# A change to a kernel

A Trainium2 kernel in Tile. Each change is traced through the code before it is run; then its result is given, and at the end why.

## The inputs

From the reference program:

~~~python
D_MODEL = 1024
BATCH = 1
SEQ = 256
DEPTH = 4
N_MIXERS = 3
N_RET_LAYERS = (DEPTH + 2) // 3
N_CONV_LAYERS = (DEPTH + 1) // 3
N_ATTN_LAYERS = DEPTH // 3
RET_QK_DIM = 256
RET_HEADS = D_MODEL // RET_QK_DIM
RET_V_DIM = 2 * RET_QK_DIM
RET_CHUNK = 128
RET_ROPE_BASE = 10000.0
RET_QK_WIDTH = RET_HEADS * RET_QK_DIM
RET_V_WIDTH = RET_HEADS * RET_V_DIM
RET_IN_WIDTH = 2 * RET_QK_WIDTH + 2 * RET_V_WIDTH
CONV_WIDTH = 31
CONV_PAD = (CONV_WIDTH - 1) // 2
ATTN_HEAD_DIM = 64
ATTN_HEADS = D_MODEL // ATTN_HEAD_DIM
DILATION_GROUPS = ((128, 1), (512, 4), (2048, 16))
N_ATTN_GROUPS = len(DILATION_GROUPS)
ATTN_IN_WIDTH = N_ATTN_GROUPS * 3 * ATTN_HEADS * ATTN_HEAD_DIM
ROPE_THETA = 500000.0
ROT_DIM = ATTN_HEAD_DIM // 4
FFN_HIDDEN = -(-8 * D_MODEL // (3 * 256)) * 256
RMS_EPS = 1e-6
LN_EPS = 1e-5
MASK_VALUE = -1e30
DEPTH_2 = 2
N_META = 16
EPS = 1e-6
A_HEADS = 4
A_WIDTH = D_MODEL
A_HEAD_DIM = A_WIDTH // A_HEADS
A_CHUNK = 64
B_WIDTH = D_MODEL
B_BLOCKS = 8
def setup_inputs(seed=0):
    out = dict(first_inputs(seed))
    for name, value in second_inputs(seed + 1).items():
        if name != "x":
            out[name + "_2"] = value
    return out
def setup_inputs(seed=0):
    import zlib
    import numpy as np
    out = dict(_drawn_inputs(seed))
    spreads = {}
    factors = {'mlstm_norm_2': 4.501,
     'lru_conv_b_2': 8.0,
     'lru_b_r_2': 200.0,
     'lru_b_i_2': 64.0,
     'c_lambda_2': 8.0,
     'c_subln_2': 20.739,
     'norm_mlp_2': 2.836,
     'lru_w_r_2': 3.277}
    for name, (base, spread) in spreads.items():
        noise = np.random.default_rng([zlib.crc32(name.encode()), seed]).standard_normal(out[name].shape)
        drawn = base * np.exp(spread * noise) if base else spread * noise
        out[name] = __import__('jax').numpy.asarray(drawn.astype(out[name].dtype))
    for name, factor in factors.items():
        out[name] = (out[name] * factor).astype(out[name].dtype)
    return out
~~~

## The kernel

This version passes the check below. Parts that the changes do not touch are left out, as marked.

~~~python
import math
from collections import deque
from contextlib import ExitStack, contextmanager
import numpy as np
import concourse.bacc as bacc
import concourse.bass as bass
import concourse.tile as tile
from concourse import mybir
from concourse.bass_utils import run_bass_kernel_spmd
F32 = mybir.dt.float32
F32R = mybir.dt.float32r
BF16 = mybir.dt.bfloat16
# ... lines 13 to 17 left out
S = 256
NM = 16
T2 = S + NM
FF = 2816
NU = FF // 128
EPS = 1e-6
# ... lines 24 to 45 left out
TOK1 = [(0, 128), (128, 128)]
TOK2 = [(0, 128), (128, 128), (256, 16)]
# ... lines 48 to 95 left out
class Times:
# ... lines 97 to 99 left out
    def span(ap):
        steps = [list(d) for d in ap.ap]
        o = ap.offset % steps[0][0] if steps[0][0] else ap.offset
        return o, o + sum((n - 1) * st for st, n in steps[1:] if st > 0) + 1
# ... lines 104 to 114 left out
class Engine:
# ... lines 116 to 120 left out
    def cost(self, name, out, ins, args):
# ... lines 122 to 127 left out
        if self.kind == "s":
# ... lines 129 to 131 left out
            if tab is not None and tab != self.table:
# ... lines 133 to 136 left out
    def __getattr__(self, name):
        f = getattr(self.engine, name)
        def call(*args, **kw):
# ... lines 140 to 144 left out
            ins = [x for x in ap if not any(x is o for o in outs)]
# ... lines 146 to 156 left out
class Kern:
    def __init__(self, nc, tc, ctx, ap, stop_after=None):
# ... lines 159 to 167 left out
        self.psp = P("ps", 1, space=PSUM)
# ... lines 169 to 184 left out
        self.feeder = None
# ... lines 186 to 194 left out
    def _advance(self, q):
        nc = self.nc
        while self.n_dma < self.nq // 2 and self.n_dma * 2 <= q + self.PD:
# ... lines 198 to 201 left out
        while self.n_split < self.nq and self.n_split <= q + self.PS:
# ... lines 203 to 209 left out
            if i % 2:
                self.raw.pop(i // 2)
            self.n_split += 1
    def blk(self, name, layer, r0, c0, n=1):
        q, pos = divmod(self.nblk, 8)
        assert pos + n <= 8
        if pos == 0:
            if self.nblk != self.hold:
                self._advance(q)
            self.q_hi.pop(q - 2, None)
            self.q_lo.pop(q - 2, None)
# ... lines 221 to 245 left out
    def w(self, *aps):
        return max([self.times.read(x.t if isinstance(x, Bank) else x) for x in aps]) + 0.05 - self.now
# ... lines 248 to 267 left out
    def bank(self):
        while not self.free:
# ... lines 270 to 275 left out
    def need(self, n, keep=None):
        while len(self.free) < n + (0 if self.idle else self.keep if keep is None else keep):
            yield 0.3
        yield max(self.bank_free.get(b, 0.0) for b in list(self.free)[:n]) - self.now
        while len(self.free) < n:
            yield 0.3
        return [self.bank() for _ in range(n)]
    def lock(self, name, most=1):
        while self.locks.get(name, 0) >= most:
# ... lines 285 to 288 left out
    def spawn(self, gen, after=0.0):
        item = [gen, self.now + after]
        self.bg.append(item)
        return item
# ... lines 293 to 308 left out
    def until(self, cond):
        n = 0
        while not cond():
# ... lines 312 to 320 left out
    def setup(self):
# ... lines 322 to 329 left out
        self.R = cp.tile([128, T2], F32, name="R")
# ... lines 331 to 383 left out
        self.ve.tensor_scalar(d, zc, 1.0, -2.0, ALU.mult, ALU.add)
        self.ve.reciprocal(d, d)
        self.ve.tensor_tensor(zc, zc, d, ALU.mult)
        p = self.log1p_series(zc, sh, "dl", 8)
        self.ve.tensor_tensor(ln, ln, p, ALU.subtract)
        self.ve.tensor_tensor(ln, ln, big, ALU.mult)
        self.lg = self.cp.tile(sh, F32, name="lg")
        self.ve.tensor_tensor(self.lg, p, ln, ALU.add)
    def decay_tables(self, j, dp):
        nc = self.nc
        for h in range(4):
            f = self.lg[:, 8 * j + h:8 * j + h + 1]
            b = self.lg[:, 8 * j + 4 + h:8 * j + 5 + h]
# ... lines 397 to 407 stand in the diff
                self.mm(ps[:n, tt:tt + 1], s[:, t0:t0 + n], self.onesD if w is None else w,
                        i == 0 and tt == 0, i == len(srcs) - 1)
    def rms_root(self, tiles, eps, ps):
        nc = self.nc
        nt = len(tiles)
        ms = self.small([128, 3], "ms")
        rs = self.small([128, 3], "rs")
        if nt == 3:
            self.gp.memset(ms[:, 2:3], 1.0)
            self.ve.tensor_scalar(ms[:, 0:2], ps[:, 0:2], eps, None, ALU.add)
            self.ve.tensor_scalar(ms[:NM, 2:3], ps[:NM, 2:3], eps, None, ALU.add)
        else:
            self.ve.tensor_scalar(ms[:, 0:2], ps[:, 0:2], eps, None, ALU.add)
        self.gp.tensor_tensor(rs[:, :nt], ms[:, :nt], self.half[:, :nt], ALU.pow)
        return ms, rs
    def bcast(self, rs, tiles, ps, o=0):
        for tt, (t0, n) in enumerate(tiles):
            self.mm(ps[:, o + t0:o + t0 + n], rs[:n, tt:tt + 1].to_broadcast([n, 128]), self.ident[:n, :n],
                    tt == 0, True)
    def prenorm_chunk(self, c, src, gain, T, perm):
        nc = self.nc
        view = (lambda a: a.rearrange("p (j i a) -> p j i a", j=4, i=4)) if perm else (lambda a: a)
        h, l = view(self.xh[:, c, :T]), view(self.xl[:, c, :T])
        g = self.vec(gain, c)
        self.ve.tensor_scalar(h, src, g, None, ALU.mult)
        if perm:
            for j in range(4):
                self.ve.scalar_tensor_tensor(out=l[:, j], in0=src[:, j], scalar=g, in1=h[:, j].bitcast(F32),
                                               op0=ALU.mult, op1=ALU.subtract)
        else:
            self.ve.scalar_tensor_tensor(out=l, in0=src, scalar=g, in1=h.bitcast(F32),
                                           op0=ALU.mult, op1=ALU.subtract)
        if c == 0:
            self.acc = self.bk.tile([128, T2], F32, name="acc", tag="acc")
            self.sc.activation(view(self.acc[:, :T]), src, AF.Square)
        else:
            sq = self.bk.tile([128, T2], F32, name="sq", tag="sq", bufs=2)
# ... lines 445 to 463 stand in the diff
    def xk(self, k, T):
        return self.xh[:, k, :T], self.xl[:, k, :T]
    def xtok(self, k, t0, n):
        return self.xh[:, k, t0:t0 + n], self.xl[:, k, t0:t0 + n]
    def view1(self, c, perm):
        v = self.X[:, c, NM:]
        return v.rearrange("p (a i j) -> p j i a", i=4, j=4) if perm else v
    def kouter(self, T, outs, key, afterk):
        for k in range(KD):
            self.feed(2)
            if k == 0:
                ws = []
                xh, xl = self.xk(0, T)
                for n, (b, o, first) in enumerate(outs):
                    w = self.blk(*key(0, n))
                    ws.append(w)
                    self.mm(b[:, o:o + T], w[0], xh, first, False)
                    self.mm(b[:, o:o + T], w[1], xh, False, False)
                for n, (b, o, first) in enumerate(outs):
                    self.mm(b[:, o:o + T], ws[n][0], xl, False, False)
            else:
                for n, (b, o, first) in enumerate(outs):
                    self.mmB(b[:, o:o + T], self.blk(*key(k, n)), self.xk(k, T), False, k == KD - 1)
    def splitp(self, src, T=T2):
        hh = self.hidp.tile([128, T], F32R, name="hh", tag="hh")
        hl = self.hidp.tile([128, T], F32R, name="hl", tag="hl")
        self.ve.tensor_copy(hh, src)
        self.ve.tensor_tensor(hl, src, hh.bitcast(F32), ALU.subtract)
        return hh, hl
# ... lines 493 to 515 left out
    def post_chunk(self, c):
# ... lines 517 to 525 left out
        if self.p_bias is None:
# ... lines 527 to 530 left out
        acc = self.p_acc
        if c0 == 0:
            self.p_acc = sq
        elif c0 == 2:
            self.gp.tensor_tensor(acc, acc, sq, ALU.add)
        elif c0 == 4:
            self.ve.tensor_tensor(acc, acc, sq, ALU.add)
            self.ve.tensor_tensor(acc[:, 0], acc[:, 0], acc[:, 1], ALU.add)
        elif c0 == 6:
            self.ve.tensor_tensor(acc[:, 0], acc[:, 0], sq[:, 0], ALU.add)
        else:
            self.p_srcs = [acc[:, 0], sq[:, 0]]
# ... lines 543 to 551 left out
    def post_copy(self, c0, n, m, on_vector):
        nc = self.nc
        for j in range(n):
            g = self.vec(self.p_gain, c0 + j)
            dst, src = self.mt[:, c0 + j], m[:, j]
            bias = None if self.p_bias is None else self.bg_out[:, c0 + j:c0 + j + 1]
            if j >= n - on_vector:
                if bias is None:
# ... lines 560 to 562 left out
            elif bias is None:
# ... lines 564 to 566 left out
    def boundary(self, perm, gain2, perm2=False, full=False):
        nc = self.nc
        T = T2 if full else S
        self.drain()
        ps = self.bank()
        self.rms_stat(self.p_srcs, TOK1, ps)
        self.warm(self.WARM[0])
        _, rs = self.rms_root(TOK1, EPS, ps)
        self.bcast(rs, TOK1, ps)
        self.warm(self.WARM[1])
        def scale(c):
            tmp = self.bk1.tile([128, S], F32, name="ptmp", tag="ptmp", bufs=3)
            self.ve.tensor_tensor(tmp, self.mt[:, c], ps[:, :S], ALU.mult)
# ... lines 580 to 582 left out
        def feed():
            scale(0)
            for c in range(KD):
# ... lines 586 to 588 left out
                self.prenorm_chunk(c, src, gain2, T, perm2)
                if c == 0:
                    scale(1)
                if c == KD - 1:
                    self.rel(ps)
                yield
        self.feeder = feed()
# ... lines 596 to 598 left out
    def feed(self, n=1):
        for _ in range(n):
            if self.feeder is not None and next(self.feeder, True):
                self.feeder = None
# ... lines 603 to 611 left out
        if i < 3:
            self.boundary(False, f"n{i + 1}0", perm2=(i + 1) % 3 == 2)
        else:
            self.boundary(False, "mix0", full=True)
    def retention(self, i, j):
        nc = self.nc
        st = {}
        rcs = self.const("rcs").rearrange("p (a t) -> p a t", a=2)
        self.Dm = self.w1.tile([128, 4, 2, S], F32, name="Dm")
        dp = self.wk.tile([128, 2, 2, S], F32, name="dp", tag="vg0")
        nc.sync.dma_start(out=dp, in_=self.ap["c_dp"].rearrange("p (a m t) -> p a m t", a=2, m=2))
        rt = self.w1.tile([128, 2, S], F32, name="rt", tag="rt")
        def w_qk(k, h, w, c):
# ... lines 625 to 631 stand in the diff
        for a in range(2):
            self.ve.tensor_tensor(rt[:, a], rcs[:, a], self.R[:, :S], ALU.mult)
        rs = self.rs
        def rope(h, w, b):
            p = b[:, :2 * S].rearrange("p (a t) -> p a t", a=2)
            t1 = self.w1.tile([128, 2, S], F32, name="t1", tag="t1")
            t2 = self.w1.tile([128, 2, S], F32, name="t2", tag="t2")
            for a, t in ((0, t1), (1, t2)):
                self.ve.tensor_tensor(t, p, rt[:, a:a + 1].to_broadcast([128, 2, S]), ALU.mult)
            self.rel(b)
            o = self.wk.tile([128, 2, S], F32, name="qk", tag=f"qk{w}")
            self.ve.tensor_tensor(o[:, 0], t1[:, 0], t2[:, 1], ALU.subtract)
            self.ve.tensor_tensor(o[:, 1], t1[:, 1], t2[:, 0], ALU.add)
            st[h, w] = o
# ... lines 646 to 652 left out
                rope(h, w, p)
        def project_vg(h):
            for w in range(2):
                o = self.wk.tile([128, 2, 512], F32, name="vg", tag=f"vg{w}")
                p = [self.bank() for _ in range(2)]
                for k in range(KD):
                    b = self.blk("ret_w_in", j, k * 128, 2048 + w * 2048 + h * 512, 4)
                    for tt, (t0, n) in enumerate(TOK1):
                        self.mmA(p[tt], b, self.xtok(k, t0, n), k == 0, k == KD - 1)
                for tt in range(2):
                    self.sc.activation(o[:, tt], p[tt].t, AF.Silu if w else AF.Copy, scale=rs[:, tt:tt + 1])
                    self.rel(p[tt])
                st[h, 2 + w] = o
# ... lines 666 to 703 stand in the diff
                tp, = yield from self.need(1)
                for c in range(2):
                    for nt in range(2):
                        self.tr(tp[:, c * S + nt * 128:c * S + nt * 128 + 128],
                                y[:, nt, (2 * half + c) * 128:(2 * half + c) * 128 + 128], self.ident)
# ... lines 709 to 731 stand in the diff
        for k in range(12):
            self.until(lambda: k in yk)
            for c in range(KD):
                self.out_mm(c, self.blk("ret_w_out", j, k * 128, c * 128), yk[k], k == 0, False)
            used[0] += 1
        self.until(lambda: 15 in yk)
        self.post_begin(f"n{i}1", 4)
        for c in range(KD):
            for k in range(12, 16):
                self.out_mm(c, self.blk("ret_w_out", j, k * 128, c * 128), yk[k], False, k == 15)
            self.post_chunk(c)
    def ffn(self, i):
        nc = self.nc
        hid = {}
        def evac(u, b):
            yield from self.wait_R()
            yield from self.lock("evac", 3)
            t = self.wk.tile([128, 2, S], F32, name="t1", tag="t1", bufs=3)
# ... lines 750 to 758 stand in the diff
            self.unlock("evac")
# ... lines 760 to 766 stand in the diff
            self.spawn(evac(u, B[u]))
        def unit(u):
            p = self.bank()
            for g in range(2):
                for k in range(KD):
                    self.mmB(p[:, g * S:(g + 1) * S], self.blk(*w_in(k, u, g)), self.xk(k, S), k == 0, k == KD - 1)
            self.spawn(evac(u, p))
        def out(u, c, last=False):
            self.out_mm(c, self.blk("ffn_w_out", i, u * 128, c * 128), hid[u], u == 0, last)
        nout = 0
        unit(4)
        self.out_alloc()
        for u in range(5, NU):
# ... lines 780 to 785 left out
        while nout < NU - 3:
# ... lines 787 to 797 left out
    def conv(self, i, j):
# ... lines 799 to 809 left out
        def evac(c, b):
# ... lines 811 to 814 left out
            self.ve.tensor_tensor(t, pv, self.R[:, None, :S].to_broadcast([128, 2, S]), ALU.mult)
            self.rel(b)
            sg = self.wk.tile([128, S], F32, name="sg", tag="sg")
            self.sc.activation(sg, t[:, 1], AF.Sigmoid, bias=self.vec("cb_in", 8 + c))
            yield 1.0
            self.ve.scalar_tensor_tensor(out=U[:, c, 15:15 + S], in0=t[:, 0], scalar=self.vec("cb_in", c), in1=sg,
# ... lines 821 to 825 left out
        def taps(c):
# ... lines 827 to 833 left out
            acc = self.wk.tile([128, S], F32, name="cacc", tag="cacc", bufs=3)
# ... lines 835 to 839 left out
            for n in range(max(len(pe), n_dv)):
                if 1 <= n < len(pe):
                    self.mm(b[:, :S], dg.pop(pe[n - 1]), U[:, c, pe[n - 1]:pe[n - 1] + S], n == 1, False)
# ... lines 843 to 852 left out
                if n < len(po):
                    k = po[n]
                    if n == 0:
                        self.sc.activation(acc, U[:, c, k:k + S], AF.Copy, scale=w(k))
                    else:
                        pr = self.wk.tile([128, S], F32, name="cpr", tag="cpr", bufs=3)
                        self.sc.activation(pr, U[:, c, k:k + S], AF.Copy, scale=w(k))
                        self.gp.tensor_tensor(acc, acc, pr, ALU.add)
                yield 0.45
            self.mm(b[:, :S], dg.pop(pe[-1]), U[:, c, pe[-1]:pe[-1] + S], False, True)
# ... lines 863 to 865 left out
            self.ve.tensor_tensor(cv[:, c], cv[:, c], acc, ALU.add)
            done.add(c)
        def stats():
            while not {0, 1} <= done:
                yield 0.5
            b, = yield from self.need(1)
            self.rms_stat([cv[:, 0], cv[:, 1]], TOK1, b, self.ones256)
# ... lines 873 to 875 left out
            self.bcast(mu, TOK1, b)
# ... lines 877 to 882 left out
            for c in range(KD):
                while c not in done:
# ... lines 885 to 897 left out
            self.rms_stat([a1, cv[:, KD - 1]], TOK1, b)
            yield 0.1
            self.rms_stat([a2, sq], TOK1, Shift(b, 2))
            m = self.small([128, 4], "lnm")
            self.ve.tensor_copy(m, b[:, :4])
            q = self.small([128, 2], "lnq")
            self.ve.tensor_tensor(q, m[:, 0:2], m[:, 0:2], ALU.mult)
            self.ve.scalar_tensor_tensor(out=q, in0=m[:, 2:4], scalar=LN_EPS, in1=q, op0=ALU.add, op1=ALU.subtract)
            rs = self.small([128, 2], "lnr")
            self.gp.tensor_tensor(rs, q, self.half[:, :2], ALU.pow)
            nm = self.small([128, 2], "lnn")
            self.ve.scalar_tensor_tensor(out=nm, in0=m[:, 0:2], scalar=-1.0, in1=rs, op0=ALU.mult, op1=ALU.mult)
            yield 1.2
            self.bcast(rs, TOK1, b)
            self.bcast(nm, TOK1, b, S)
            ln["b"] = b
# ... lines 914 to 920 stand in the diff
            self.spawn(evac(c, B[c]))
        self.spawn(stats())
        for c in range(4, KD):
            p = self.bank()
            for g in range(2):
                for k in range(KD):
                    self.mmB(p[:, g * S:(g + 1) * S], self.blk(*w_in(k, c, g)), self.xk(k, S), k == 0, k == KD - 1)
            self.spawn(evac(c, p))
        self.drain()
        b = ln["b"]
        yk = []
        self.out_alloc()
        self.post_begin(f"n{i}1", 3, "cb_out")
        def act(c):
# ... lines 935 to 937 left out
            s = self.wk.tile([128, S], F32, name="sg", tag="sg")
# ... lines 939 to 948 left out
        self.rel(b)
        for c in range(KD):
            for k in range(5, KD):
                self.out_mm(c, self.blk("conv_w_out", j, k * 128, c * 128), yk[k], False, k == KD - 1)
            self.post_chunk(c)
    def attention(self, i, j):
        nc = self.nc
        W = 1024
        def col(g, w, c):
            return g * 3 * W + w * W + c
        def vtile(b):
            return self.wk.tile([128, 2, 3, 512], F32, name="av", tag="av", bufs=2)
        acs = self.const("acs").rearrange("p (a t) -> p a t", a=2)
# ... lines 962 to 968 stand in the diff
                w = self.blk("attn_w_in", j, k * 128, col(g, 2, 0), 4)
                for tt, (t0, n) in enumerate(TOK1):
                    self.mmA(B[g, tt], w, self.xtok(k, t0, n), k == 0, k == KD - 1)
        self.until(lambda: self.Rok)
        rs = self.rs
        qt = self.w1.tile([128, 2, S], F32, name="qt", tag="rt")
        kt = acs
        for g in range(3):
            for tt in range(2):
                self.sc.activation(v[0][:, tt, g], B[g, tt].t, AF.Copy, scale=rs[:, tt:tt + 1])
                self.rel(B[g, tt])
        self.ve.tensor_tensor(kt, acs, self.R[:, None, :S].to_broadcast([128, 2, S]), ALU.mult)
        self.ve.tensor_scalar(qt, kt, -0.125, None, ALU.mult)
        st = {}
        def project_v(b):
            v[b] = vtile(b)
            for g in range(3):
                p = [self.bank() for _ in range(2)]
                for k in range(KD):
                    w = self.blk("attn_w_in", j, k * 128, col(g, 2, 512 * b), 4)
                    for tt, (t0, n) in enumerate(TOK1):
                        self.mmA(p[tt], w, self.xtok(k, t0, n), k == 0, k == KD - 1)
                for tt in range(2):
                    self.sc.activation(v[b][:, tt, g], p[tt].t, AF.Copy, scale=rs[:, tt:tt + 1])
                    self.rel(p[tt])
        def project_qk(c):
            for g in range(3):
# ... lines 996 to 1003 left out
                self.ve.stream_shuffle(sh.rearrange("p a t -> p (a t)"), p[:, :2 * S], SHUF)
                for w, tab in ((0, qt), (1, kt)):
                    self.ve.tensor_tensor(o[:, w], p[:, w * S:(w + 1) * S], tab[:, 0], ALU.mult)
                self.rel(p)
                for w, tab in ((0, qt), (1, kt)):
                    self.ve.tensor_tensor(sh[:, w], sh[:, w], tab[:, 1], ALU.mult)
                self.ve.tensor_tensor(o, o, sh, ALU.add)
                st[c, g] = o
        yk = {}
        def core(c):
            qk = [st.pop((c, g)) for g in range(3)]
            vb = v[c // 4]
            pts = {}
# ... lines 1017 to 1083 stand in the diff
        self.out_alloc()
        for k in range(KD - 2):
            self.until(lambda: k in yk)
            for c in range(KD):
                self.out_mm(c, self.blk("attn_w_out", j, k * 128, c * 128), yk[k], k == 0, False)
        self.post_begin(f"n{i}1", 2)
        for c in range(KD):
            for k in (KD - 2, KD - 1):
                self.until(lambda: k in yk)
                self.out_mm(c, self.blk("attn_w_out", j, k * 128, c * 128), yk[k], False, k == KD - 1)
            self.post_chunk(c)
    def res_add(self, c, p, gain=None):
        nc = self.nc
        self.ve.tensor_tensor(self.X[:, c], self.X[:, c], p[:, :T2], ALU.add)
        self.rel(p)
        if gain is not None:
            self.prenorm_chunk(c, self.X[:, c], gain, T2, False)
    def ab_setup(self):
        nc = self.nc
        lam = self.vec("lam", 0, 8)
        sp = self.softplus_tail(lam, [128, 8], "la")
# ... lines 1105 to 1107 left out
        self.ve.tensor_tensor(spl, sp, mx, ALU.add)
# ... lines 1109 to 1122 left out
        self.ve.tensor_tensor(self.nlam, dots[:, 1:2], dots[:, 0:1], ALU.subtract)
        self.ve.tensor_scalar(self.nlam, self.nlam, -LAMBDA_INIT, None, ALU.add)
        self.sub2 = self.cp.tile([128, 1], F32, name="sub2")
        self.ve.tensor_scalar(self.sub2, self.vec("subln", 0), 1.0 - LAMBDA_INIT, None, ALU.mult)
    def ab(self):
        nc = self.nc
        wr = self.w1.tile([128, 16, 128], F32, name="wr")
        nc.sync.dma_start(out=wr, in_=self.ap["lru_w"])
        tri = self.const("tri")
        st, yk, G = {}, {}, {}
        def col(w, h, c):
            return w * 1024 + h * 256 + c * 128
        def w_in(k, c0):
# ... lines 1136 to 1142 stand in the diff
            w, h, c = n
            t = self.wk.tile([128, T2], F32, name="pq", tag=f"p{w}{c}")
            self.sc.copy(t, p[:, :T2])
            self.rel(p)
            st[n] = t
        def project(n):
            p = self.bank()
            for k in range(KD):
                self.mmB(p[:, :T2], self.blk(*w_in(k, col(*n))), self.xk(k, T2), k == 0, k == KD - 1)
            keep(n, p)
        gs = self.w1.tile([128, T2], F32, name="gs")
        self.sc.copy(gs[:8], B["g"][:8, :T2])
        self.rel(B["g"])
# ... lines 1156 to 1159 left out
        def gate_chain():
            yield from self.wait_R()
            rs, ms = self.rs, self.ms
            self.ve.tensor_scalar(kr, rs, 1.0 / 16, None, ALU.mult)
            self.ve.tensor_scalar(hr, rs, 0.5, None, ALU.mult)
            ri = self.w1.tile([128, 3], F32, name="ri")
            self.ve.tensor_tensor(ri, ms, rs, ALU.mult)
            G.update(rs=rs)
            p, = yield from self.need(1)
            for tt, (t0, n) in enumerate(TOK2):
# ... lines 1170 to 1173 left out
            for tt, (t0, n) in enumerate(TOK2):
                self.ve.scalar_tensor_tensor(out=gf[:n, tt], in0=p[:n, 8 * tt:8 * tt + 8], scalar=rs[:n, tt:tt + 1],
# ... lines 1176 to 1179 left out
            sp = self.softplus_tail(f, [128, 3, 4], "gs")
            lf = self.w1.tile([128, 3, 4], F32, name="glf")
            self.ve.tensor_scalar(lf, f, 0.0, None, ALU.min)
            self.ve.tensor_tensor(lf, lf, sp, ALU.subtract)
            yield 4.5
            p, = yield from self.need(1)
            for tt, (t0, n) in enumerate(TOK2):
                for a in range(tt + 1):
                    na = TOK2[a][1]
# ... lines 1189 to 1193 left out
            for tt, (t0, n) in enumerate(TOK2):
# ... lines 1195 to 1200 left out
            for tt, (t0, n) in enumerate(TOK2):
# ... lines 1202 to 1210 left out
            for tt, (t0, n) in enumerate(TOK2):
# ... lines 1212 to 1215 left out
            for tt, (t0, n) in enumerate(TOK2):
# ... lines 1217 to 1225 left out
        def core(h):
            while "em" not in G or (3, h, 1) not in st:
                yield 0.5
            yield from self.lock("core")
            rs = G["rs"]
            q = [st.pop((0, h, c)) for c in range(2)]
            k = [st.pop((1, h, c)) for c in range(2)]
# ... lines 1233 to 1251 left out
            A = self.wk.tile([128, 432], F32, name="A", tag="pn", bufs=1)
# ... lines 1253 to 1258 left out
            sg = self.w1.tile([128, 3, 256], F32, name="osg", tag="osg")
            self.gp.memset(vt[:, :, 256:258], 1.0)
            for w, dst in ((2, vt), (3, sg)):
                src = [st.pop((w, h, c)) for c in range(2)]
                for tt, (t0, n) in enumerate(TOK2):
# ... lines 1264 to 1266 left out
                    self.sc.activation(dst[:n, tt, :256], p[:n, :256], AF.Copy if w == 2 else AF.Tanh,
                                         scale=(rs if w == 2 else hr)[:n, tt:tt + 1])
                    self.rel(p)
                    yield 0.2
            ss = self.small([128, 3], "mss")
            dn = self.small([128, 3], "mdn")
            self.gp.memset(ss, 1.0)
# ... lines 1274 to 1276 left out
            for tt, (t0, n) in enumerate(TOK2):
                num, = yield from self.need(1)
                for a in range(tt + 1):
                    na, o0 = TOK2[a][1], seg[a][4] + t0 - seg[a][2]
                    self.mm(num[:n, :258], A[:na, o0:o0 + n], vt[:na, a], a == 0, a == tt)
                yield 0.1
                self.ve.scalar_tensor_tensor(out=wv[:n, tt], in0=sg[:n, tt], scalar=1.0, in1=num[:n, :256],
# ... lines 1284 to 1286 left out
                self.sc.activation(sg[:n, tt], wv[:n, tt], AF.Square, accum_out=ss[:n, tt:tt + 1])
# ... lines 1288 to 1290 left out
            rr = self.small([128, 3], "rr3")
            self.ve.scalar_tensor_tensor(out=ss, in0=ss, scalar=1.0 / 256, in1=dn, op0=ALU.mult, op1=ALU.add)
            self.gp.tensor_tensor(rr, ss, self.half, ALU.pow)
            yield 1.2
            for tt, (t0, n) in enumerate(TOK2):
                self.ve.tensor_scalar(wv[:n, tt], wv[:n, tt], rr[:n, tt:tt + 1], None, ALU.mult)
            yield 0.6
            for c in range(2):
                tp, = yield from self.need(1)
                for tt, (t0, n) in enumerate(TOK2):
                    self.tr(tp[:, t0:t0 + n], wv[:n, tt, c * 128:c * 128 + 128], self.ident[:n, :n])
                hh = self.hidp.tile([128, T2], F32R, name="hh", tag="hh")
                hl = self.hidp.tile([128, T2], F32R, name="hl", tag="hl")
                mn = self.vec("mnorm", 2 * h + c)
                self.sc.activation(hh, tp[:, :T2], AF.Copy, scale=mn)
                yield 0.4
                self.ve.scalar_tensor_tensor(out=hl, in0=tp[:, :T2], scalar=mn, in1=hh.bitcast(F32),
                                               op0=ALU.mult, op1=ALU.subtract)
                self.rel(tp)
                yk[2 * h + c] = (hh, hl)
            self.unlock("core")
# ... lines 1312 to 1317 left out
        def rec(c, p):
# ... lines 1319 to 1321 left out
            self.ve.tensor_tensor(xb[:, 3:3 + T2], p[:, :T2], self.R, ALU.mult)
# ... lines 1323 to 1345 left out
        def gate(c, p):
            g = self.wk.tile([128, T2], F32, name="gx", tag="gx", bufs=LRU_B)
            self.ve.tensor_tensor(g, p[:, :T2], self.R, ALU.mult)
            self.rel(p)
            lru.setdefault(c, {}).update(g=g)
        def rec_fin(cs):
            while not all("xc" in lru.get(c, {}) and "g" in lru[c] for c in cs):
# ... lines 1353 to 1360 left out
            for c in cs:
                d = lru.pop(c)
# ... lines 1363 to 1372 left out
        self.spawn(gate_chain())
        self.until(lambda: self.Rok)
        def head(h):
# ... lines 1376 to 1378 left out
            self.spawn(core(h), 0.5)
        def recs(cs):
            for c in cs:
                self.spawn(rec(c, raw(0, c)))
                gate(c, raw(1024, c))
            self.spawn(rec_fin(cs))
# ... lines 1385 to 1395 left out
    def out2(self, name, order, ops, early, gain, layer=0):
# ... lines 1397 to 1400 left out
        acc = [self.bank() for c in range(na)]
        for k in order[:early]:
            self.until(lambda: k in ops)
            for c in range(na):
                self.mmB(acc[c][:, :T2], w(k, c), ops[k], k == first, False)
        for c in range(KD):
            p, ks = (acc[c], order[early:]) if c < na else (self.bank(), order)
            for k in ks:
                self.until(lambda: k in ops)
                self.mmB(p[:, :T2], w(k, c), ops[k], k == first, k == order[-1])
            self.res_add(c, p, gain)
    def mlp(self, l, gain):
        nc = self.nc
        hid = {}
        def evac(u, p):
            yield from self.wait_R()
            yield from self.lock("evac", 2)
            t = self.wk.tile([128, T2], F32, name="hf2", tag="xb")
# ... lines 1419 to 1426 stand in the diff
            return "mlp_w1_2", l, k * 128, u * 128
        def unit(u):
            p = self.bank()
            for k in range(KD):
# ... lines 1431 to 1437 stand in the diff
        for u in range(6, 18):
            unit(u)
        self.out2("mlp_w2_2", list(range(16)), hid, 0, None, l)
        for u in range(18, 32):
            unit(u)
        self.out2("mlp_w2_2", list(range(16, 32)), hid, 14, gain, l)
    def diff(self):
        nc = self.nc
        st, yk = {}, {}
        def w_in(k, n):
            return "c_w_in_2", 0, k * 128, n[0] * 1024 + n[1] * 128
        ccs = self.const("ccs").rearrange("p (a t) -> p a t", a=2)
# ... lines 1450 to 1456 stand in the diff
        qt = self.w1.tile([128, 2, T2], F32, name="cqt", tag="cqt")
        kt = self.w1.tile([128, 2, T2], F32, name="ckt", tag="ckt")
        self.ve.tensor_tensor(kt, ccs, self.R[:, None, :].to_broadcast([128, 2, T2]), ALU.mult)
        self.ve.tensor_scalar(qt, kt, -0.125, None, ALU.mult)
        idb = self.w1.tile([128, 128], BF16, name="idb")
        mkb = self.w1.tile([128, 128], BF16, name="mkb")
        self.ve.tensor_copy(idb, self.ident)
        self.ve.tensor_copy(mkb, cmask)
        def keep(n, p):
            w, h = n
            t = self.wk.tile([128, T2], F32, name="cq", tag=f"p{w}", bufs=3)
            if w == 2:
                self.sc.copy(t, p[:, :T2])
# ... lines 1470 to 1479 left out
            st[n] = t
# ... lines 1481 to 1486 left out
        def core(h):
            yield from self.lock("soft")
            q, k = st.pop((0, h)), st.pop((1, h))
            pd, E, rds = [], {}, {}
            for tts in ((0, 1), (2,)):
                sp = yield from self.need(2)
                at = {}
                for tt in tts:
                    t0, n = TOK2[tt]
                    nk, o = t0 + n, t0 if tt < 2 else 0
                    for a in range(2):
                        r = slice(64 * a, 64 * a + 64)
                        s = at[tt, a] = sp[a][:n, o:o + nk]
                        self.mm(s, q[r, t0:nk], k[r, :nk], True, False)
                    for a in range(2):
                        self.mm(sp[a][:n, o + t0:o + nk], idb[:n, :n], mkb[:n, :n], False, True)
                yield 0.2
                for tt in tts:
                    t0, n = TOK2[tt]
# ... lines 1506 to 1508 left out
                    for a in range(2):
                        self.ve.tensor_reduce(out=mn[:n, a:a + 1], in_=at[tt, a], op=ALU.min,
                                                axis=mybir.AxisListType.X)
                    for a in range(2):
                        s = self.wk.tile([128, T2], F32, name="cs", tag=f"cs{a}", bufs=3)
                        self.sc.activation(s[:n, :nk], at[tt, a], AF.Exp, scale=-1.0, bias=mn[:n, a:a + 1],
# ... lines 1515 to 1518 left out
                self.rel(*sp)
            yield 0.4
            for tt, (t0, n) in enumerate(TOK2):
# ... lines 1522 to 1533 left out
            while (2, h) not in st:
                yield 0.3
            v = st.pop((2, h))
            pv, = yield from self.need(1)
            for tt, (t0, n) in enumerate(TOK2):
                self.tr(pv[:n, tt * 128:tt * 128 + 128], v[:, t0:t0 + n], self.ident)
            vt = self.wk.tile([128, 3, 128], F32, name="cvt", tag="cvt")
            for tt, (t0, n) in enumerate(TOK2):
                self.sc.activation(vt[:n, tt], pv[:n, tt * 128:tt * 128 + 128], AF.Copy, scale=rs[:n, tt:tt + 1])
            self.rel(pv)
            yield 0.3
            pT = self.wk.tile([128, 432], F32, name="cpT", tag="as")
            tp, = yield from self.need(1)
            for a, (s0, na) in enumerate(TOK2):
                for tt in range(a, 3):
                    t0, n = TOK2[tt]
                    o0 = offs[a] + t0 - s0
                    self.tr(tp[:na, o0:o0 + n], pd[tt][:n, s0:s0 + na], self.ident[:n, :n])
            self.sc.copy(pT[:, :416], tp[:, :416])
            self.sc.copy(pT[:16, 416:], tp[:16, 416:432])
            self.rel(tp)
            yield 1.0
            ss = self.small([128, 3], "mss")
            self.gp.memset(ss, 1.0)
            op, = yield from self.need(1)
            for tt, (t0, n) in enumerate(TOK2):
                for a in range(tt + 1):
                    s0, na = TOK2[a]
                    o0 = offs[a] + t0 - s0
                    self.mm(op[:n, tt * 128:tt * 128 + 128], pT[:na, o0:o0 + n], vt[:na, a], a == 0, a == tt)
            for tt, (t0, n) in enumerate(TOK2):
                junk = self.w1.tile([128, 512], F32, name="junk", tag="junk")
                self.sc.activation(junk[:n, :128], op[:n, tt * 128:tt * 128 + 128], AF.Square,
                                     accum_out=ss[:n, tt:tt + 1])
            yield 0.8
            rr = self.small([128, 3], "rr3")
            self.ve.tensor_scalar(ss, ss, 1.0 / 128, EPS, ALU.mult, ALU.add)
            self.gp.tensor_tensor(rr, ss, self.half, ALU.pow)
            yield 1.2
            y = self.wk.tile([128, 3, 128], F32, name="cy", tag="cy")
            for tt, (t0, n) in enumerate(TOK2):
                self.sc.activation(y[:n, tt], op[:n, tt * 128:tt * 128 + 128], AF.Copy, scale=rr[:n, tt:tt + 1])
            self.rel(op)
            yield 0.8
            tp, = yield from self.need(1)
            for tt, (t0, n) in enumerate(TOK2):
                self.tr(tp[:, t0:t0 + n], y[:n, tt], self.ident[:n, :n])
            hh = self.hidp.tile([128, T2], F32R, name="hh", tag="hh")
            hl = self.hidp.tile([128, T2], F32R, name="hl", tag="hl")
            self.sc.activation(hh, tp[:, :T2], AF.Copy, scale=self.sub2)
            yield 0.4
            self.ve.scalar_tensor_tensor(out=hl, in0=tp[:, :T2], scalar=self.sub2, in1=hh.bitcast(F32),
                                           op0=ALU.mult, op1=ALU.subtract)
            self.rel(tp)
            yk[h] = (hh, hl)
# ... lines 1589 to 1591 left out
        self.spawn(core(0), 1.0)
        self.spawn(core(1), 4.0)
        for h in range(2, KD):
            for w in range(3):
                project((w, h))
                if w == 1:
                    self.until(lambda: h - 2 in yk)
                    self.spawn(core(h), 1.0)
        self.out2("c_w_out_2", list(range(8)), yk, 7, "mlp1")
    def final(self):
        nc = self.nc
        acc = self.bk.tile([128, T2], F32, name="acc", tag="acc")
        for c in range(KD):
            if c == 0:
                self.sc.activation(acc[:, :S], self.X[:, c, NM:], AF.Square)
            else:
                sq = self.bk.tile([128, T2], F32, name="sq", tag="sq", bufs=2)
                self.sc.activation(sq[:, :S], self.X[:, c, NM:], AF.Square)
                if c < KD - 1:
                    self.gp.tensor_tensor(acc[:, :S], acc[:, :S], sq[:, :S], ALU.add)
        ps = self.bank()
        self.rms_stat([acc[:, :S], sq[:, :S]], TOK1, ps)
        _, rs = self.rms_root(TOK1, EPS, ps)
        self.bcast(rs, TOK1, ps)
        for c in range(0, KD, 2):
            o = self.wk.tile([128, 2, S], F32, name="fo", tag="t1", bufs=4)
            for a in range(2):
                self.ve.scalar_tensor_tensor(out=o[:, a], in0=self.X[:, c + a, NM:], scalar=self.vec("fin", c + a),
                                               in1=ps[:, :S], op0=ALU.mult, op1=ALU.mult)
# ... lines 1621 to 1661 left out
def pack(inputs):
    f = {k: np.asarray(v) for k, v in inputs.items()}
    c = {}
    chunks = lambda a: np.ascontiguousarray(a.reshape(-1, 128).T)
    xT = lambda a: np.ascontiguousarray(a.T.reshape(KD, 128, -1).transpose(1, 0, 2))
# ... lines 1667 to 1714 left out
def kernel(**inputs):
# ... lines 1716 to 1723 left out
    return np.ascontiguousarray(out.transpose(1, 0, 2).reshape(D, S).T).reshape(1, S, D)
~~~

## The check

Each version is built for the chip and then run in the instruction-level simulator with its race detector on. The run must end, and the outputs must be finite and agree with the reference within bounds. A version can fail by a data race, a semaphore race, a deadlock, NaN or inf, wrong values, a read of memory that it has not written, or a refusal by the build. The simulator fills memory that was never written with NaN and refuses most reads of bytes that still belong to an earlier tile. Tile gives a tile its slot at its first write; tiles of one tag take their slots in the order in which the code first writes them, while other ready work may be reordered; a deadlock over slots is found when the kernel is built.

## Change 1, to the kernel above

~~~diff
--- before.py
+++ after.py
@@ -397,11 +397,12 @@
             e = self.wk.tile([128, 128], F32, name="de", tag="de")
             self.ve.tensor_scalar(e, dp[:, 0, 0, 0:128], f, None, ALU.mult)
             self.ve.scalar_tensor_tensor(out=e, in0=dp[:, 1, 0, 0:128], scalar=b, in1=e, op0=ALU.mult, op1=ALU.add)
+            yield self.w(e)
             self.sc.activation(self.Dm[:, h, 0, 128:], dp[:, 0, 0, 128:], AF.Exp, scale=f)
             self.sc.activation(self.Dm[:, h, 1, 0:128], dp[:, 1, 1, 0:128], AF.Exp, scale=b)
             self.sc.activation(self.Dm[:, h, 0, 0:128], e, AF.Exp)
             self.sc.activation(self.Dm[:, h, 1, 128:], e, AF.Exp)
-            yield 1.0
+            yield self.w(self.Dm[:, h])
     def rms_stat(self, srcs, tiles, ps, w=None):
         for i, s in enumerate(srcs):
             for tt, (t0, n) in enumerate(tiles):
@@ -445,19 +446,24 @@
             self.sc.activation(view(sq[:, :T]), src, AF.Square)
             self.gp.tensor_tensor(self.acc[:, :T], self.acc[:, :T], sq[:, :T], ALU.add)
     def prenorm_finish(self, T, tiles):
+        while self.feeder is not None:
+            yield 0.3
+        yield self.w(self.acc[:, :T])
         ps, = yield from self.need(1, 0)
         self.rms_stat([self.acc[:, :T]], tiles, ps)
+        yield self.w(ps)
         ms, rs = self.rms_root(tiles, EPS, ps)
-        yield 2.6
+        yield self.w(rs)
         self.bcast(rs, tiles, ps)
+        yield self.w(ps)
         self.sc.copy(self.R[:, :T], ps[:, :T])
         self.rel(ps)
         self.ms, self.rs = ms, rs
-        yield 0.3
+        yield self.w(self.R[:, :T])
         self.Rok = True
-    def start_norm(self, T, tiles, after):
+    def start_norm(self, T, tiles):
         self.Rok = False
-        self.spawn(self.prenorm_finish(T, tiles), after)
+        self.spawn(self.prenorm_finish(T, tiles))
     def wait_R(self):
         while not self.Rok:
             yield 0.2
@@ -625,7 +631,7 @@
             return "ret_w_in", j, k * 128, w * 1024 + h * 256 + c * 128
         hw = [(h, w) for h in range(2) for w in range(2)]
         B = {n: self.bank() for n in hw}
-        self.start_norm(S, TOK1, 16.0)
+        self.start_norm(S, TOK1)
         self.kouter(S, [(B[n], c * S, c == 0) for n in hw for c in range(2)],
                     lambda k, m: w_qk(k, *hw[m // 2], m % 2), None)
         self.until(lambda: self.Rok)
@@ -666,38 +672,43 @@
         yk, used = {}, [0]
         def core(h):
             yield from self.lock("core")
+            while (h, 1) not in st:
+                yield 0.3
             q, k = st[h, 0], st[h, 1]
+            yield self.w(q, k)
             sp, = yield from self.need(1)
             for mt in range(2):
                 for c in range(2):
                     self.mm(sp[:, mt * S:(mt + 1) * S], k[:, c, mt * 128:(mt + 1) * 128], q[:, c], c == 0, c == 1)
             at = self.wk.tile([128, 2, S], F32, name="at", tag="at", bufs=1)
-            yield 0.2
+            yield self.w(sp)
             self.ve.scalar_tensor_tensor(out=at, in0=sp[:, :2 * S].rearrange("p (a t) -> p a t", a=2),
-                                           scalar=1.0 / 16, in1=self.Dm[:, h], op0=ALU.mult, op1=ALU.mult)
+                                         scalar=1.0 / 16, in1=self.Dm[:, h], op0=ALU.mult, op1=ALU.mult)
             self.rel(sp)
-            yield 2.0
             while (h, 3) not in st:
-                yield 0.5
+                yield 0.3
             v, g = st[h, 2], st[h, 3]
             ss = self.small([128, 2], "ss")
             rr = self.small([128, 2], "rr")
             y = self.wk.tile([128, 2, 512], F32, name="y", tag="y", bufs=1)
+            yield self.w(at, v)
             op = yield from self.need(2)
             for nt in range(2):
                 o = op[nt]
                 for mt in range(2):
                     self.mm(o, at[:, mt, nt * 128:(nt + 1) * 128], v[:, mt], mt == 0, mt == 1)
+                yield self.w(o)
                 self.sc.activation(y[:, nt], o.t, AF.Square, accum_out=ss[:, nt:nt + 1])
-                yield 0.3
+            yield self.w(ss)
             self.ve.tensor_scalar(ss, ss, 1.0 / 512, EPS, ALU.mult, ALU.add)
             self.gp.tensor_tensor(rr, ss, self.half[:, :2], ALU.pow)
-            yield 1.2
+            yield self.w(rr, g)
             for nt in range(2):
                 self.ve.scalar_tensor_tensor(out=y[:, nt], in0=op[nt].t, scalar=rr[:, nt:nt + 1], in1=g[:, nt],
-                                               op0=ALU.mult, op1=ALU.mult)
+                                             op0=ALU.mult, op1=ALU.mult)
                 self.rel(op[nt])
-            yield 2.0
+                yield 0.3
+            yield self.w(y)
             for half in range(2):
                 while 4 * h + 2 * half + 2 > 12 + used[0]:
                     yield 0.3
@@ -709,23 +720,25 @@
                 for c in range(2):
                     hh = self.hidp.tile([128, S], F32R, name="hh", tag="hh")
                     hl = self.hidp.tile([128, S], F32R, name="hl", tag="hl")
+                    yield self.w(tp)
                     self.sc.copy(hh, tp[:, c * S:(c + 1) * S])
+                    yield self.w(hh)
                     self.ve.tensor_tensor(hl, tp[:, c * S:(c + 1) * S], hh.bitcast(F32), ALU.subtract)
                     yk[4 * h + 2 * half + c] = (hh, hl)
                 self.rel(tp)
-                yield 0.3
+                yield 0.1
             self.unlock("core")
         rope(0, 0, B[0, 0])
         rope(0, 1, B[0, 1])
         tables = self.spawn(self.decay_tables(j, dp))
-        self.spawn(core(0), 6.0)
+        self.spawn(core(0))
         rope(1, 0, B[1, 0])
         rope(1, 1, B[1, 1])
         project_vg(0)
         for h in range(1, 4):
             if h >= 2:
                 project_qk(h)
-            self.spawn(core(h), 3.5)
+            self.spawn(core(h))
             self.until(lambda: tables not in self.bg)
             project_vg(h)
         self.out_alloc()
@@ -750,9 +763,10 @@
             pv = b[:, :2 * S].rearrange("p (a t) -> p a t", a=2)
             self.ve.tensor_tensor(t, pv, self.R[:, None, :S].to_broadcast([128, 2, S]), ALU.mult)
             self.rel(b)
+            yield self.w(t)
             sg = self.wk.tile([128, S], F32, name="sg", tag="sg", bufs=3)
             self.sc.activation(sg, t[:, 0], AF.Silu)
-            yield 1.0
+            yield self.w(sg)
             h = self.wk.tile([128, S], F32, name="hf", tag="hf", bufs=3)
             self.ve.tensor_tensor(h, sg, t[:, 1], ALU.mult)
             hid[u] = self.splitp(h, S)
@@ -760,7 +774,7 @@
         def w_in(k, u, g):
             return "ffn_w_in", i, k * 128, g * FF + u * 128
         B = [self.bank() for _ in range(4)]
-        self.start_norm(S, TOK1, 15.5)
+        self.start_norm(S, TOK1)
         self.kouter(S, [(B[u], g * S, g == 0) for u in range(4) for g in range(2)],
                     lambda k, m: w_in(k, m // 2, m % 2), None)
         for u in range(4):
@@ -914,7 +928,7 @@
         self.ones256 = self.cp.tile([128, 1], F32, name="ones256")
         self.ve.memset(self.ones256, 1.0 / 256)
         B = [self.bank() for _ in range(4)]
-        self.start_norm(S, TOK1, 15.5)
+        self.start_norm(S, TOK1)
         self.kouter(S, [(B[c], g * S, g == 0) for c in range(4) for g in range(2)],
                     lambda k, m: w_in(k, m // 2, m % 2), None)
         for c in range(4):
@@ -962,7 +976,7 @@
         amask = self.const("amask").rearrange("p (a k) -> p a k", a=2)
         v = {0: vtile(0)}
         B = {(g, tt): self.bank() for g in range(3) for tt in range(2)}
-        self.start_norm(S, TOK1, 20.0)
+        self.start_norm(S, TOK1)
         for k in range(KD):
             self.feed(2)
             for g in range(3):
@@ -1017,67 +1031,67 @@
             def scores(hh):
                 r = slice(64 * hh, 64 * hh + 64)
                 ss = []
+                yield self.w(*qk)
                 for q in range(2):
                     sp, = yield from self.need(1)
                     qs = slice(128 * q, 128 * q + 128)
                     self.mm(sp[:, 0:S], qk[0][r, 0, qs], qk[0][r, 1, :], True, True)
                     for g in (1, 2):
                         self.mm(sp[:, 128 + 128 * g:256 + 128 * g], qk[g][r, 0, qs], qk[g][r, 1, qs], True, True)
-                    yield 0.1
+                    yield self.w(sp)
                     s = self.wk.tile([128, 512], F32, name="as", tag="as")
                     mn = self.small([128, 1], "mn")
                     self.ve.tensor_tensor_reduce(out=s, in0=sp.t, in1=amask[:, q], scale=1.0, scalar=3e38,
                                                    op0=ALU.add, op1=ALU.min, accum_out=mn)
                     self.rel(sp)
                     den = self.small([128, 1], "den")
+                    yield self.w(s)
                     self.sc.activation(s, s, AF.Exp, scale=-1.0, bias=mn, accum_out=den)
                     ss.append((s, den))
-                    yield 0.4
-                yield 0.8
                 for q, (s, den) in enumerate(ss):
+                    yield self.w(s)
                     rd = self.small([128, 1], "rd")
                     self.ve.reciprocal(rd, den)
                     pn = self.wk.tile([128, 512], F32, name="pn", tag="pn", bufs=2)
                     self.ve.tensor_scalar(pn, s, rd, None, ALU.mult)
                     pts[hh, q] = pn
-                    yield 0.4
             def values(hh, op):
                 r = slice(64 * hh, 64 * hh + 64)
                 vc = (c % 4) * 128 + 64 * hh
                 pT = []
                 for q in range(2):
+                    pn = pts.pop((hh, q))
+                    yield self.w(pn)
                     tp, = yield from self.need(1)
-                    pn = pts.pop((hh, q))
                     for b in range(4):
                         self.tr(tp[:, b * 128:b * 128 + 128], pn[:, b * 128:b * 128 + 128], self.ident)
+                    yield self.w(tp)
                     pt = self.wk.tile([128, 4, 128], F32, name="pt", tag="pt")
                     self.sc.copy(pt, tp[:].rearrange("p (b t) -> p b t", b=4))
                     self.rel(tp)
                     pT.append(pt)
-                    yield 0.3
-                yield 0.6
                 for q in range(2):
+                    yield self.w(pT[q])
                     for b, (tt, g) in enumerate(((0, 0), (1, 0), (q, 1), (q, 2))):
                         self.mm(op[r, 128 * q:128 * q + 128], vb[:, tt, g, vc:vc + 64], pT[q][:, b], b == 0, b == 3)
-                    yield 0.1
             yield from self.lock("core")
             yield from scores(0)
-            yield 2.0
             op, = yield from self.need(1)
             yield from values(0, op)
             yield from scores(1)
-            yield 2.0
             yield from values(1, op)
+            yield self.w(op)
             hh_ = self.hidp.tile([128, S], F32R, name="hh", tag="hh")
             hl_ = self.hidp.tile([128, S], F32R, name="hl", tag="hl")
             self.sc.copy(hh_, op[:, :S])
+            yield self.w(hh_)
             self.ve.tensor_tensor(hl_, op[:, :S], hh_.bitcast(F32), ALU.subtract)
             self.rel(op)
             yk[c] = (hh_, hl_)
             self.unlock("core")
         for c in range(KD):
             project_qk(c)
-            self.spawn(core(c), 3.0)
+            self.spawn(core(c))
             if c == 2:
                 project_v(1)
             self.until(lambda: c - 1 < 0 or c - 1 in yk)
@@ -1136,7 +1150,7 @@
             return "ab_w_in_2", 0, k * 128, c0
         names = ["g", (0, 0, 0), (0, 0, 1), (1, 0, 0), (1, 0, 1), (2, 0, 0)]
         B = {n: self.bank() for n in names}
-        self.start_norm(T2, TOK2, 10.0)
+        self.start_norm(T2, TOK2)
         self.kouter(T2, [(B[n], 0, True) for n in names],
                     lambda k, m: ("gates", 0, k * 128, 0) if m == 0 else w_in(k, col(*names[m])), None)
         def keep(n, p):
@@ -1419,8 +1433,9 @@
             self.ve.scalar_tensor_tensor(out=t, in0=p[:, :T2], scalar=0.0, in1=self.R, op0=ALU.max, op1=ALU.mult)
             self.rel(p)
             s = self.wk.tile([128, T2], F32, name="hs2", tag="xc")
+            yield self.w(t)
             self.sc.activation(s, t, AF.Square)
-            yield 0.8
+            yield self.w(s)
             hid[u] = self.splitp(s)
             self.unlock("evac")
         def w1(k, u):
@@ -1431,7 +1446,7 @@
                 self.mmB(p[:, :T2], self.blk(*w1(k, u)), self.xk(k, T2), k == 0, k == KD - 1)
             self.spawn(evac(u, p))
         B = [self.bank() for _ in range(6)]
-        self.start_norm(T2, TOK2, 10.0)
+        self.start_norm(T2, TOK2)
         self.kouter(T2, [(B[u], 0, True) for u in range(6)], w1, None)
         for u in range(6):
             self.spawn(evac(u, B[u]))
@@ -1450,7 +1465,7 @@
         cmask = self.const("cmask")
         names = [(w, h) for h in range(2) for w in range(3)]
         B = {n: self.bank() for n in names}
-        self.start_norm(T2, TOK2, 10.0)
+        self.start_norm(T2, TOK2)
         self.kouter(T2, [(B[n], 0, True) for n in names], lambda k, m: w_in(k, names[m]), None)
         self.until(lambda: self.Rok)
         rs = self.rs
~~~

### Trace

1. The hunks, in order.
- `decay_tables`: a yield on `e` between the two VectorE writes of `e` and the four ScalarE writes of `self.Dm[:, h]`; the closing 1.0 becomes a wait on `Dm`.
- `prenorm_finish` and `start_norm`: fixed delays become a feeder wait and waits on `acc`, `ps`, `rs`, `R`; one PSUM bank.
- `retention`: `start_norm` without a delay; `core` waits on `q,k`, `sp`, `at,v`, `o`, `ss`, `rr,g`, `y`, `tp`, `hh` (tags `at`, `y`, `hh`, `hl`); `core(0)` is spawned without its 6.0, the others without 3.5.
- `ffn`: waits on `t` and `sg` (tags `t1`, `sg`, `hf`).
- `conv`: only the `start_norm` call.
- `attention`: `scores` and `values` wait on data (tags `as`, `pn`, `pt`); `core(c)` loses its 3.0.
- `ab`, `mlp`, `diff`: the `start_norm` calls; in `mlp` waits on `t` and `s` (tags `xb`, `xc`).

2. What a yield does. `spawn` stores `[gen, self.now + after]`, and `w` returns the modelled ready time plus 0.05 less `self.now`. These yields emit no semaphore or instruction. They choose when a generator emits its next instructions. Tile derives dependencies from the emitted order, so a consumer must be emitted after its producer. The question for each removed delay is whether it was the thing that ordered emission. A negative value is harmless if it merely means already due; `need` already yields `max(...) - self.now`.

3. Prenorm. Can the feeder wait run forever? `feed()` yields eight times for `KD` of 8 chunks (1024/128), and `kouter` calls `self.feed(2)` for each of eight k. Two resumptions per k end the generator on the ninth, at k = 4 at the latest. Attention has its own `self.feed(2)`. The last `prenorm_chunk` precedes the end, so `acc` is complete in emission order before `rms_stat`. In the second block `res_add` emits all chunks before `start_norm`. Banks: attention holds six, the boundary's `ps` is released at c = 7, and `need(1, 0)` takes one. At most eight are held. This closes with `while self.feeder is not None`.

4. Inside the same generator: `rms_stat` writes `ps`, `rms_root` reads it, `bcast` overwrites it, `sc.copy` reads it, then `rel`. Emission order is unchanged, and `Rok` still follows the write of `R`. It closes there.

5. `decay_tables`, before. On its first step for h = 0 the generator emitted `e` twice, then all four activations into `Dm[:, 0]`, with no yield between. So the first resumption of `tables` emitted `Dm[:, 0]` whole. `core(0)` started 6.0 after its spawn, and the four heads took about 4.0.

6. `decay_tables`, after. The first resumption emits only the two writes of `e`, then `yield self.w(e)`. None of the four `Dm` activations, not even the two that do not use `e`, is emitted until the modelled end of `e`. `core(0)` is now due at the same time as `tables`. Its path to `Dm` is `lock("core")` (free), `(0, 1)` in `st` (set by `rope(0, 1)` before the spawn), `yield self.w(q, k)`, `need(1)`, four score matmuls, `yield self.w(sp)`, then `scalar_tensor_tensor(out=at, ... in1=self.Dm[:, h]`. No wait names `Dm` or `tables`. Is the order held by some other line?

7. The main thread does `self.until(lambda: tables not in self.bg)` only in the loop over h = 1..3, after `project_vg(0)` and after `self.spawn(core(h))`. It protects the slot of tag `vg0`, not `core(0)`. During `project_vg(0)` both generators run freely. So only model times order them.

8. The times, by the Trainium skill's VectorE formulas (fp32 `tensor_tensor`, PSUM source 120+N cycles, SBUF 58+N, at 0.96 GHz). One `rope` is two 512-wide PSUM products (about 0.66 µs each) and two 256-wide combinations (about 0.33 µs each): about 2 µs. At spawn time the vector queue has `rope(0,0)` and `rope(0,1)`, so q and k are ready about 4 to 4.5 µs later. `rope(1,0)` and `rope(1,1)` are called by the main thread straight after the spawns. If generators are resumed as PE work is emitted, in `project_vg(0)`, the writes of `e` queue behind all four ropes: `e` ends near 8.5 to 9 µs. `core(0)` wakes near 4.5, emits four 256-wide fp32 score matmuls of order 2 µs in all, and wakes on `sp` near 6.5.

9. At that point `core(0)` emits its read of `Dm[:, 0]` while the first write to `Dm` is due only near 9. `self.Dm = self.w1.tile(...)` was just made anew in this `retention` call, and a tile gets its slot at its first write. The read therefore names a tile that nobody has written in program order, and there is no producer for Tile to make it wait on. The lines that resume generators are left out; were `tables` resumed inside the vector calls before `rope(1,0)`, `e` would end near 5 and the order would hold. A long bank wait could hide it too, but `project_vg(0)` takes only two banks and others are free.

10. Other places in `retention`. `at` and `y` have `bufs=1` and lie under the `core` lock. `v` and `g` are guarded by `(h, 3) not in st`. `op[nt]` is released after its last read. `hh` is written before `hl`, with a yield between inside one generator. The `used` guard: at h = 3 the last half needs 16 ≤ 12 + used; the main loop raises `used` from earlier heads' `yk`. No new cycle.

11. `ffn` and `mlp`. The added yield lies between the write of `t` and the first write of `sg` or `s`. The `evac` lock allows three and two in flight, and `t1`, `sg`, `hf` have three slots in `ffn`. In `mlp` the bufs of `xb` and `xc` are not stated in the shown lines, but the number in flight does not grow. `unlock` follows `splitp`.

12. `attention`. `qk` is popped from `st` after `project_qk(c)` filled it; `v[1]` is made at c = 2, before `core(4)`. Two `pn` tiles are made by `scores(0)`, and both are read in `values(0)` before `scores(1)`. `pts.pop` moved above `need`, still after its write. `op` is read by `sc.copy` after both `values`. These close on the generator's own sequence.

13. Weighing. Every changed wait stays within one generator's own order except `Dm`, which crosses from `tables` to `core(0)`. The old first-step emission plus 6.0 ordered it; the new split and undelayed spawn leave no ordering line, and the estimated times put the read first. It is met in layer 0. The forecast is a read of a never-written tile; the doubt is the omitted scheduler, under which the order might happen to hold.

Verdict before the run: it reads memory that it has not written, or goes out of bounds (chance of passing: 36 in 100).

### Result

The version read memory that it had not written, or went out of bounds.

~~~text
RuntimeError: Attempt to read data for sbuf tensor Dm_273 (id: 60) accessed memory that's uninitialized
~~~

## Trying a fix

Steps 6 to 9 found this fault. `Dm_273` in the message is the `self.Dm` tile of step 9, whose slice `self.Dm[:, h]` is read by `core` with h = 0 before `tables` emits its ScalarE writes. A repair can make `core` wait for that emission, head by head.

~~~diff
--- before.py
+++ after.py
@@ -403,4 +403,5 @@
             self.sc.activation(self.Dm[:, h, 0, 0:128], e, AF.Exp)
             self.sc.activation(self.Dm[:, h, 1, 128:], e, AF.Exp)
+            self.Dm_heads = h + 1
             yield self.w(self.Dm[:, h])
     def rms_stat(self, srcs, tiles, ps, w=None):
@@ -625,4 +626,5 @@
         rcs = self.const("rcs").rearrange("p (a t) -> p a t", a=2)
         self.Dm = self.w1.tile([128, 4, 2, S], F32, name="Dm")
+        self.Dm_heads = 0
         dp = self.wk.tile([128, 2, 2, S], F32, name="dp", tag="vg0")
         nc.sync.dma_start(out=dp, in_=self.ap["c_dp"].rearrange("p (a m t) -> p a m t", a=2, m=2))
@@ -673,8 +675,8 @@
         def core(h):
             yield from self.lock("core")
-            while (h, 1) not in st:
+            while (h, 1) not in st or self.Dm_heads <= h:
                 yield 0.3
             q, k = st[h, 0], st[h, 1]
-            yield self.w(q, k)
+            yield self.w(q, k, self.Dm[:, h])
             sp, = yield from self.need(1)
             for mt in range(2):
~~~

The count passes h only after all four activations on `self.Dm[:, h]` are emitted, so the read has its producer in program order, in both retention layers. While waiting, `core` holds its lock but no bank, and `tables` needs neither, so no cycle arises. The remaining risk is a second fault behind this one: later cores may lag and leave tiles of tags such as `vg0` or `hh` waiting for a slot. Passing is the likelier outcome. Chance of passing: 77 in 100.

The patched version passed the check.

The run confirms that a hold on `self.Dm_heads` removes the error; the patched version was not run on a chip. It cures the fault but adds more order than needed: the four score matmuls, which read only q and k, are now emitted only after the writes of `self.Dm[:, h]` and their modelled end. By the printed code a hold just before the `scalar_tensor_tensor` that writes `at` would do. That h = 0 was the reader is likely; the message names no head.

## Why change 1 failed

A read's dependency on its write, taken from emission order, exists only if the write is emitted before the read, and a modelled ready time does not supply that. Before the change, the 6.0 in `self.spawn(core(0), 6.0)` and the unbroken emission of all four writes kept the order by timing alone; no condition held it.

On a chip (not run) the same program would multiply the scores by whatever bytes stood there, so it would be harmed too.

The trace in hindsight. The forecast was right, and by the real cause; steps 6 and 7 decided it. The count in step 3 holds by the printed `feed()` as a bound, provided that the left-out lines in it do not yield: eight yields, and the ninth resumption falls at k = 4 at the latest. Step 3 is false for `ab` where it says that in the second block `res_add` emits all chunks before `start_norm`: `boundary(False, "mix0", full=True)` emits the chunks of `mix0`, through its feeder. Step 13 is too wide in saying that every changed wait but `Dm` stays within one generator: `acc` comes from the feeder and q, k, v and g come from the main thread, though the feeder wait and the tests on `st` hold those. Steps 8 and 9 were an estimate, since the lines that resume generators are left out; the failing run settles that a read came before its write, but not the microsecond figures. Step 11 left the slots of `xb` and `xc` open; the patched version passed with those lines unchanged, so no fault showed there.

To carry over. When fixed delays between generators are replaced by waits on data, check for each tile that one generator writes and another reads that some condition, or a spawn placed after the write, holds the reader until the write has been emitted; a modelled ready time alone does not.
